# S5 input path reworked: channel-major projection with a DRAM round trip in place of token-major projection and TensorE transposes, and the S5 tables reordered to match

A Trainium2 kernel in Tile, reviewed for correctness before it was run.

## The reference

~~~python
import math
import jax
import jax.numpy as jnp
from jax import lax
import numpy as np
D_MODEL = 1024
BATCH = 1
SEQ = 512
DEPTH = 2
D_MIX = D_MODEL
HEAD_DIM = 64
ATTN_WIDTH = D_MIX // 2
ATTN_HEADS = ATTN_WIDTH // HEAD_DIM
ATTN_KV_HEADS = 2
ATTN_REP = ATTN_HEADS // ATTN_KV_HEADS
ATTN_SCALE = HEAD_DIM ** -0.5
ROPE_DIM = HEAD_DIM // 4
ROPE_THETA = 500000.0
IDX_HEADS = 8
IDX_DIM = HEAD_DIM
IDX_W_SCALE = (IDX_HEADS ** -0.5) * (IDX_DIM ** -0.5)
TOPK_MAX = 256
Q_BLOCK = 128
S5_WIDTH = D_MIX // 4
S5_GROUP_CH = 16
S5_GROUPS = S5_WIDTH // S5_GROUP_CH
S5_STATE = 64
SSD_WIDTH = D_MIX - ATTN_WIDTH - S5_WIDTH
SSD_HEAD_DIM = 64
SSD_HEADS = SSD_WIDTH // SSD_HEAD_DIM
SSD_NGROUPS = 2
SSD_STATE = 64
SSD_CONV = 4
SSD_CHUNK = 128
SSD_XBC = SSD_WIDTH + 2 * SSD_NGROUPS * SSD_STATE
D_FF = 4 * D_MODEL
EPS = 1e-6
IN_SIZES = (ATTN_WIDTH, ATTN_KV_HEADS * HEAD_DIM, ATTN_KV_HEADS * HEAD_DIM,
            IDX_HEADS * IDX_DIM, IDX_DIM, IDX_HEADS,
            S5_WIDTH,
            SSD_WIDTH, SSD_XBC, SSD_HEADS)
N_IN = sum(IN_SIZES)
kernel_name = 'hybrid_dsa_s5_ssd_block'
def _rms(x):
    xf = x.astype(jnp.float32)
    return xf * lax.rsqrt(jnp.mean(xf * xf, axis=-1, keepdims=True) + EPS)
def _rmsnorm(x, g):
    return (_rms(x) * g).astype(x.dtype)
def _split(z, sizes):
    out = []
    start = 0
    for n in sizes:
        out.append(z[..., start:start + n])
        start += n
    return out
def _rope_tables(s):
    pos = jnp.arange(s, dtype=jnp.float32)
    inv_freq = ROPE_THETA ** (-jnp.arange(0, ROPE_DIM, 2, dtype=jnp.float32) / ROPE_DIM)
    ang = pos[:, None] * inv_freq[None, :]
    return jnp.cos(ang), jnp.sin(ang)
def _partial_rope(x, cos, sin):
    half = ROPE_DIM // 2
    x1 = x[..., :half]
    x2 = x[..., half:ROPE_DIM]
    rot = jnp.concatenate([x1 * cos - x2 * sin, x2 * cos + x1 * sin,
                           x[..., ROPE_DIM:].astype(jnp.float32)], axis=-1)
    return rot.astype(x.dtype)
def _gather_rows(table, idx):
    return jax.vmap(lambda t, i: t[i])(table, idx)
def _dsa_mixer(q, k, v, qi, ki, wi, q_g, k_g, ki_g, cos, sin):
    b, s, _ = q.shape
    cos_h, sin_h = cos[:, None, :], sin[:, None, :]
    q = _partial_rope(_rmsnorm(q.reshape(b, s, ATTN_HEADS, HEAD_DIM), q_g), cos_h, sin_h)
    k = _partial_rope(_rmsnorm(k.reshape(b, s, ATTN_KV_HEADS, HEAD_DIM), k_g), cos_h, sin_h)
    v = v.reshape(b, s, ATTN_KV_HEADS, HEAD_DIM)
    qi = _partial_rope(qi.reshape(b, s, IDX_HEADS, IDX_DIM), cos_h, sin_h)
    ki = _partial_rope(_rmsnorm(ki, ki_g), cos, sin)
    wi = wi.astype(jnp.float32) * IDX_W_SCALE
    topk = min(TOPK_MAX, s // 4)
    nb = s // Q_BLOCK
    key_pos = jnp.arange(s, dtype=jnp.int32)
    def blocks(a):
        return a.reshape((b, nb, Q_BLOCK) + a.shape[2:]).swapaxes(0, 1)
    def attend(args):
        q_b, qi_b, wi_b, start = args
        q_pos = start + jnp.arange(Q_BLOCK, dtype=jnp.int32)
        idx_logits = jnp.einsum('bqhd,bsd->bqhs', qi_b, ki).astype(jnp.float32)
        score = jnp.einsum('bqh,bqhs->bqs', wi_b, jax.nn.relu(idx_logits))
        admissible = key_pos[None, :] <= q_pos[:, None]
        score = jnp.where(admissible[None], score, -jnp.inf)
        _, sel = lax.top_k(score, topk)
        valid = sel <= q_pos[None, :, None]
        k_sel = _gather_rows(k, sel)
        v_sel = _gather_rows(v, sel)
        qg = q_b.reshape(b, Q_BLOCK, ATTN_KV_HEADS, ATTN_REP, HEAD_DIM)
        logits = jnp.einsum('bqgrd,bqkgd->bqgrk', qg, k_sel).astype(jnp.float32) * ATTN_SCALE
        logits = jnp.where(valid[:, :, None, None, :], logits, -jnp.inf)
        p = jax.nn.softmax(logits, axis=-1).astype(v_sel.dtype)
        o = jnp.einsum('bqgrk,bqkgd->bqgrd', p, v_sel)
        return o.reshape(b, Q_BLOCK, ATTN_WIDTH)
    starts = jnp.arange(nb, dtype=jnp.int32) * Q_BLOCK
    out = lax.map(attend, (blocks(q), blocks(qi), blocks(wi), starts))
    return out.swapaxes(0, 1).reshape(b, s, ATTN_WIDTH)
def _complex_affine_combine(e1, e2):
    a1r, a1i, b1r, b1i = e1
    a2r, a2i, b2r, b2i = e2
    ar = a2r * a1r - a2i * a1i
    ai = a2r * a1i + a2i * a1r
    br = a2r * b1r - a2i * b1i + b2r
    bi = a2r * b1i + a2i * b1r + b2i
    return (ar, ai, br, bi)
def _s5_mixer(u, lam_re, lam_im, log_step, b_re, b_im, c_re, c_im, d_skip, glu_w, glu_b):
    b, s, _ = u.shape
    uf = u.astype(jnp.float32).reshape(b, s, S5_GROUPS, S5_GROUP_CH)
    step = jnp.exp(log_step.astype(jnp.float32))[:, None]
    lr = lam_re.astype(jnp.float32)
    li = lam_im.astype(jnp.float32)
    mag = jnp.exp(lr * step)
    ab_re = mag * jnp.cos(li * step)
    ab_im = mag * jnp.sin(li * step)
    den = lr * lr + li * li
    cr = ((ab_re - 1.0) * lr + ab_im * li) / den
    ci = (ab_im * lr - (ab_re - 1.0) * li) / den
    bb_re = cr[..., None] * b_re - ci[..., None] * b_im
    bb_im = cr[..., None] * b_im + ci[..., None] * b_re
    bu_re = jnp.einsum('bsgh,gph->bsgp', uf, bb_re)
    bu_im = jnp.einsum('bsgh,gph->bsgp', uf, bb_im)
    a_re = jnp.broadcast_to(ab_re, bu_re.shape)
    a_im = jnp.broadcast_to(ab_im, bu_re.shape)
    _, _, xr, xi = lax.associative_scan(_complex_affine_combine, (a_re, a_im, bu_re, bu_im), axis=1)
    y = jnp.einsum('bsgp,ghp->bsgh', xr, c_re) - jnp.einsum('bsgp,ghp->bsgh', xi, c_im)
    y = y.reshape(b, s, S5_WIDTH) + d_skip * u.astype(jnp.float32)
    y = jax.nn.gelu(y)
    return (y * jax.nn.sigmoid(y @ glu_w + glu_b)).astype(u.dtype)
def _causal_dwconv(x, w, bias):
    out = lax.conv_general_dilated(x, w[:, None, :].astype(x.dtype), window_strides=(1,),
                                   padding=((SSD_CONV - 1, 0),),
                                   dimension_numbers=('NWC', 'WIO', 'NWC'),
                                   feature_group_count=x.shape[-1])
    return out + bias
def _ssd_chunked(x, a_dt, bmat, cmat):
    b, s, h, p = x.shape
    n = bmat.shape[-1]
    c, l = s // SSD_CHUNK, SSD_CHUNK
    x = x.reshape(b, c, l, h, p)
    bmat = bmat.reshape(b, c, l, h, n)
    cmat = cmat.reshape(b, c, l, h, n)
    a = a_dt.reshape(b, c, l, h).transpose(0, 3, 1, 2)
    a_cs = jnp.cumsum(a, axis=-1)
    seg = a_cs[..., :, None] - a_cs[..., None, :]
    causal = jnp.tril(jnp.ones((l, l), dtype=bool))
    decay = jnp.exp(jnp.where(causal, seg, -jnp.inf))
    scores = jnp.einsum('bclhn,bcshn->bhcls', cmat, bmat) * decay
    y_diag = jnp.einsum('bhcls,bcshp->bclhp', scores, x)
    decay_states = jnp.exp(a_cs[..., -1:] - a_cs)
    states = jnp.einsum('bclhn,bhcl,bclhp->bchpn', bmat, decay_states, x)
    chunk_decay = jnp.exp(a_cs[..., -1])
    def step(carry, inp):
        st, dec = inp
        return carry * dec[:, :, None, None] + st, carry
    init = jnp.zeros((b, h, p, n), dtype=x.dtype)
    _, prev = lax.scan(step, init, (states.transpose(1, 0, 2, 3, 4), chunk_decay.transpose(2, 0, 1)))
    prev = prev.transpose(1, 0, 2, 3, 4)
    y_off = jnp.einsum('bclhn,bchpn,bhcl->bclhp', cmat, prev, jnp.exp(a_cs))
    return (y_diag + y_off).reshape(b, s, h, p)
def _ssd_mixer(z, xbc, dt_raw, conv_w, conv_b, dt_bias, a_log, d_skip, norm_g):
    b, s, _ = xbc.shape
    xbc = jax.nn.silu(_causal_dwconv(xbc, conv_w, conv_b))
    xs, bm, cm = _split(xbc, (SSD_WIDTH, SSD_NGROUPS * SSD_STATE, SSD_NGROUPS * SSD_STATE))
    xs = xs.reshape(b, s, SSD_HEADS, SSD_HEAD_DIM).astype(jnp.float32)
    rep = SSD_HEADS // SSD_NGROUPS
    bm = jnp.repeat(bm.reshape(b, s, SSD_NGROUPS, SSD_STATE).astype(jnp.float32), rep, axis=2)
    cm = jnp.repeat(cm.reshape(b, s, SSD_NGROUPS, SSD_STATE).astype(jnp.float32), rep, axis=2)
    dt = jax.nn.softplus((dt_raw + dt_bias).astype(jnp.float32))
    a = -jnp.exp(a_log.astype(jnp.float32))
    y = _ssd_chunked(xs * dt[..., None], dt * a, bm, cm)
    y = y + d_skip[:, None] * xs
    y = y.reshape(b, s, SSD_WIDTH) * jax.nn.silu(z.astype(jnp.float32))
    y = _rms(y.reshape(b, s, SSD_NGROUPS, SSD_WIDTH // SSD_NGROUPS)).reshape(b, s, SSD_WIDTH)
    return (y * norm_g).astype(z.dtype)
def setup_inputs(seed: int = 0) -> dict:
    key = jax.random.key(seed)
    ks = jax.random.split(key, 26)
    f32 = jnp.float32
    def nrm(k, shape, scale):
        return jax.random.normal(k, shape, f32) * scale
    def gain(k, shape):
        return 1.0 + 0.02 * jax.random.normal(k, shape, f32)
    lam_im = jnp.broadcast_to(jnp.pi * jnp.arange(S5_STATE, dtype=f32), (DEPTH, S5_GROUPS, S5_STATE))
    ssd_dt = jnp.exp(jax.random.uniform(ks[18], (DEPTH, SSD_HEADS), f32, math.log(0.001), math.log(0.1)))
    return {
        'x': nrm(ks[0], (BATCH, SEQ, D_MODEL), 1.0),
        'norm_mix_g': gain(ks[1], (DEPTH, D_MODEL)),
        'w_in': nrm(ks[2], (DEPTH, D_MODEL, N_IN), D_MODEL ** -0.5),
        'attn_q_norm_g': gain(ks[3], (DEPTH, HEAD_DIM)),
        'attn_k_norm_g': gain(ks[4], (DEPTH, HEAD_DIM)),
        'idx_k_norm_g': gain(ks[5], (DEPTH, IDX_DIM)),
        's5_lambda_re': -0.5 + 0.01 * jax.random.normal(ks[6], (DEPTH, S5_GROUPS, S5_STATE), f32),
        's5_lambda_im': lam_im + 0.01 * jax.random.normal(ks[7], (DEPTH, S5_GROUPS, S5_STATE), f32),
        's5_log_step': jax.random.uniform(ks[8], (DEPTH, S5_GROUPS), f32, math.log(0.001), math.log(0.1)),
        's5_b_re': nrm(ks[9], (DEPTH, S5_GROUPS, S5_STATE, S5_GROUP_CH), (2 * S5_GROUP_CH) ** -0.5),
        's5_b_im': nrm(ks[10], (DEPTH, S5_GROUPS, S5_STATE, S5_GROUP_CH), (2 * S5_GROUP_CH) ** -0.5),
        's5_c_re': nrm(ks[11], (DEPTH, S5_GROUPS, S5_GROUP_CH, S5_STATE), S5_STATE ** -0.5),
        's5_c_im': nrm(ks[12], (DEPTH, S5_GROUPS, S5_GROUP_CH, S5_STATE), S5_STATE ** -0.5),
        's5_d': nrm(ks[13], (DEPTH, S5_WIDTH), 1.0),
        's5_glu_w': nrm(ks[14], (DEPTH, S5_WIDTH, S5_WIDTH), S5_WIDTH ** -0.5),
        's5_glu_b': nrm(ks[15], (DEPTH, S5_WIDTH), 0.01),
        'ssd_conv_w': nrm(ks[16], (DEPTH, SSD_CONV, SSD_XBC), SSD_CONV ** -0.5),
        'ssd_conv_b': nrm(ks[17], (DEPTH, SSD_XBC), 0.01),
        'ssd_dt_bias': ssd_dt + jnp.log(-jnp.expm1(-ssd_dt)),
        'ssd_a_log': jnp.log(jax.random.uniform(ks[19], (DEPTH, SSD_HEADS), f32, 1.0, 16.0)),
        'ssd_d': 1.0 + 0.01 * jax.random.normal(ks[20], (DEPTH, SSD_HEADS), f32),
        'ssd_norm_g': gain(ks[21], (DEPTH, SSD_WIDTH)),
        'w_out': nrm(ks[22], (DEPTH, D_MIX, D_MODEL), D_MIX ** -0.5),
        'norm_mlp_g': gain(ks[23], (DEPTH, D_MODEL)),
        'w_up': nrm(ks[24], (DEPTH, D_MODEL, D_FF), D_MODEL ** -0.5),
        'w_down': nrm(ks[25], (DEPTH, D_FF, D_MODEL), D_FF ** -0.5),
    }
def reference(x, norm_mix_g, w_in, attn_q_norm_g, attn_k_norm_g, idx_k_norm_g,
              s5_lambda_re, s5_lambda_im, s5_log_step, s5_b_re, s5_b_im, s5_c_re, s5_c_im,
              s5_d, s5_glu_w, s5_glu_b,
              ssd_conv_w, ssd_conv_b, ssd_dt_bias, ssd_a_log, ssd_d, ssd_norm_g,
              w_out, norm_mlp_g, w_up, w_down):
    cos, sin = _rope_tables(x.shape[1])
    for l in range(DEPTH):
        h = _rmsnorm(x, norm_mix_g[l])
        z = h @ w_in[l]
        q, k, v, qi, ki, wi, u5, z_ssd, xbc, dt_raw = _split(z, IN_SIZES)
        attn_out = _dsa_mixer(q, k, v, qi, ki, wi, attn_q_norm_g[l], attn_k_norm_g[l],
                              idx_k_norm_g[l], cos, sin)
        s5_out = _s5_mixer(u5, s5_lambda_re[l], s5_lambda_im[l], s5_log_step[l],
                           s5_b_re[l], s5_b_im[l], s5_c_re[l], s5_c_im[l],
                           s5_d[l], s5_glu_w[l], s5_glu_b[l])
        ssd_out = _ssd_mixer(z_ssd, xbc, dt_raw, ssd_conv_w[l], ssd_conv_b[l], ssd_dt_bias[l],
                             ssd_a_log[l], ssd_d[l], ssd_norm_g[l])
        mix = jnp.concatenate([attn_out, s5_out, ssd_out], axis=-1) @ w_out[l]
        x = x + mix.astype(x.dtype)
        h2 = _rmsnorm(x, norm_mlp_g[l])
        x = x + ((jax.nn.relu(h2 @ w_up[l]) ** 2) @ w_down[l]).astype(x.dtype)
    return x
_first_inputs = setup_inputs
def setup_inputs(seed=0):
    import zlib
    import numpy as np
    out = dict(_first_inputs(seed))
    spreads = {}
    factors = {'attn_q_norm_g': 8.0,
     'attn_k_norm_g': 8.0,
     'idx_k_norm_g': 4.678,
     's5_lambda_re': 64.0,
     's5_lambda_im': 13.147,
     's5_log_step': 15.168,
     's5_b_re': 20.831,
     's5_b_im': 20.119,
     's5_c_re': 23.171,
     's5_c_im': 22.366,
     's5_glu_b': 34.841,
     'ssd_conv_b': 6.525,
     'ssd_d': 24.193,
     'ssd_norm_g': 4.546}
    for name, (base, spread) in spreads.items():
        noise = np.random.default_rng([zlib.crc32(name.encode()), seed]).standard_normal(out[name].shape)
        drawn = base * np.exp(spread * noise) if base else spread * noise
        out[name] = jnp.asarray(drawn.astype(out[name].dtype))
    for name, factor in factors.items():
        out[name] = (out[name] * factor).astype(out[name].dtype)
    return out
_narrow_inputs = setup_inputs
def setup_inputs(seed=0):
    out = dict(_narrow_inputs(seed))
    wider = {'s5_lambda_im': 12.0,
     's5_b_re': 12.0,
     's5_b_im': 12.0,
     's5_c_re': 12.0,
     's5_c_im': 12.0,
     'ssd_a_log': 4.36,
     'ssd_d': 3.66}
    for name, times in wider.items():
        mean = out[name].mean()
        out[name] = (mean + times * (out[name] - mean)).astype(out[name].dtype)
    return out
_drawn_inputs = setup_inputs
def setup_inputs(seed=0):
    import zlib
    import numpy as np
    out = dict(_drawn_inputs(seed))
    spreads = {}
    factors = {'s5_lambda_im': 8.0,
     's5_log_step': 8.0,
     's5_b_re': 8.0,
     's5_b_im': 8.0,
     's5_c_re': 8.0,
     's5_c_im': 8.0}
    for name, (base, spread) in spreads.items():
        noise = np.random.default_rng([zlib.crc32(name.encode()), seed]).standard_normal(out[name].shape)
        drawn = base * np.exp(spread * noise) if base else spread * noise
        out[name] = jnp.asarray(drawn.astype(out[name].dtype))
    for name, factor in factors.items():
        out[name] = (out[name] * factor).astype(out[name].dtype)
    return out
~~~

## The kernel before

This version passed the check below.

Parts that the change does not touch are left out, as marked.

~~~python
import math
from contextlib import ExitStack, nullcontext
import numpy as np
import concourse.bass as bass
import concourse.tile as tile
from concourse import mybir
from concourse._compat import with_exitstack
F32 = mybir.dt.float32
F32R = mybir.dt.float32r
I32 = mybir.dt.int32
AF = mybir.ActivationFunctionType
ALU = mybir.AluOpType
AX = mybir.AxisListType
PSUM = bass.MemoryType.PSUM
P = 128
D = 1024
S = 512
L = 2
NB = S // P
KC = D // P
DH = 64
NH = 8
FF = 4096
EPS = 1e-6
NEG = -1.0e30
SENT = -3.0e38
ATT_SCALE = DH ** -0.5
IDX_SCALE = (NH ** -0.5) * (DH ** -0.5)
# ... lines 29 to 31 left out
GBUFS = {"g": 52, "t": 16}
BANKS = {"m": 4, "a": 4}
EARLY = 2
S5_ON_DVE = True
CONV_ON_ACT = False
_PLAN = {
# ... lines 38 to 51 left out
PLAN = (
# ... lines 53 to 77 left out
WB = (3, 5)
OUTER = {"tok": True, "chan": True}
AHEAD = (3, 1)
# ... lines 81 to 90 left out
NCOL = _n
# ... lines 92 to 97 left out
NROW = _n
# ... lines 99 to 104 left out
NCON = _n
W_SL = {"kv": (0, 332), "qi": (332, 512), "u5": (844, 256), "q": (1100, 512), "z": (1612, 256), "xa": (1868, 256),
# ... lines 107 to 118 left out
class Slabs:
# ... lines 120 to 127 left out
    def load(self, upto):
        for src in self.srcs[len(self.raw):upto]:
# ... lines 130 to 132 left out
            else:
                t = net.wp.tile([P, 512], F32, tag="wraw", name=net.nm("wraw"), bufs=WB[0])
            k, n = src.shape[0] // P, src.shape[1]
            v = t[:, :k * n].rearrange("p (k n) -> p k n", k=k)
            net.nc.sync.dma_start(v, src.rearrange("(k p) n -> p k n", p=P))
            self.raw.append(v)
    def split(self, upto):
        upto = min(upto, len(self.srcs))
        self.load(upto)
        for raw in self.raw[len(self.hl):upto]:
# ... lines 143 to 145 left out
            hi, lo = [net.wp.tile([P, 512], F32R, tag=t, name=net.nm(t), bufs=WB[1])[:, :k * n]
                      .rearrange("p (k n) -> p k n", k=k) for t in ("whi", "wlo")]
            nc.scalar.activation(hi, raw, AF.Copy)
            nc.vector.tensor_tensor(lo, raw, hi.bitcast(F32), ALU.subtract)
            self.hl.append((hi, lo))
    def next(self, n=1):
        self.load(self.i + n + AHEAD[0])
        self.split(self.i + n + AHEAD[1])
        self.i += n
        return self.hl[self.i - n:self.i]
    def take(self, n, tiles, outer):
        if outer:
            for j in range(n):
                hi, lo = self.next()[0]
# ... lines 160 to 163 left out
        for t in range(tiles):
            for j in range(n):
                if t == 0:
                    cur += self.next()
                elif t == tiles - 1:
                    self.load(self.i + AHEAD[0] + j)
                    self.split(self.i + AHEAD[1] + j)
                yield t, j, cur[j][0], cur[j][1]
class Net:
    def __init__(self, ctx, tc, a, taps=None):
        self.tc, self.nc, self.a = tc, tc.nc, a
        self.taps = taps or {}
        e = ctx.enter_context
        self.cp = e(tc.tile_pool(name="cp", bufs=1))
        self.xp = e(tc.tile_pool(name="xp", bufs=1))
        self.wp = e(tc.tile_pool(name="wp", bufs=3))
        self.gp = e(tc.tile_pool(name="gp", bufs=1))
        self.tp = e(tc.tile_pool(name="tp", bufs=1))
        self.kp = e(tc.tile_pool(name="kp", bufs=1))
        self.sp = e(tc.tile_pool(name="sp", bufs=4))
        self.pp = {k: e(tc.tile_pool(name=f"p{k}", bufs=n, space=PSUM)) for k, n in BANKS.items()}
        self.uid = 0
        self.gate = None
    def nm(self, s):
        self.uid += 1
        return f"{s}_{self.uid}"
    def g(self, shape=(P, 512), dt=F32, name="g", tag="g"):
        tag = tag if tag in GBUFS else "g"
        return self.gp.tile(list(shape), dt, tag=tag, name=self.nm(name), bufs=GBUFS[tag])
    def h(self, shape=(P, 512), dt=F32, name="h"):
        return self.g(shape, dt, name, "h")
    def tt(self, shape=(P, 512), dt=F32, name="t"):
        return self.g(shape, dt, name, "t")
    def small(self, n, tag="g"):
        t = self.g(name="scr", tag=tag)
        left = iter(range(512 // n))
        return lambda: (lambda i: t[:, i * n:i * n + n])(next(left))
    def s(self, shape, dt=F32, name="s", bufs=None, tag=None):
        t = tag or name
        return self.sp.tile(list(shape), dt, tag=t, name=self.nm(t), **({"bufs": bufs} if bufs else {}))
    def ps(self, k, shape=(P, 512), name="px"):
        k = k if k in BANKS else "a" if "a" in BANKS else "m"
        return self.pp[k].tile(list(shape), F32, tag=f"p{k}", name=self.nm(name))
    def tap(self, name, t, view=None):
        if name in self.taps:
            self.nc.sync.dma_start(self.taps[name] if view is None else view(self.taps[name]), t)
    def col(self, name, l, i=0, w=1):
        o, n = _cc[name]
# ... lines 212 to 221 left out
    def load(self):
        nc, a = self.nc, self.a
        self.cols = self.cp.tile([P, NCOL], F32, name="cols")
        nc.sync.dma_start(self.cols, a["cols"])
        self.rows = self.cp.tile([P, NROW], F32, name="rows")
        self.cons = self.cp.tile([P, NCON], F32, name="cons")
        self.x = []
        self.slabs = Slabs(self)
        for l in range(L):
            self.add_slabs(l)
        for c in range(KC):
            t = self.xp.tile([P, S], F32, tag=f"x{c}", name=f"x{c}")
            nc.sync.dma_start(t, a["xT"][c * P:(c + 1) * P, :])
            self.x.append(t)
            self.slabs.load(min(3 * c // 2 + 1, EARLY))
            if c == 0:
                nc.sync.dma_start(self.rows, a["rows"].partition_broadcast(P))
        nc.sync.dma_start(self.cons, a["cons"])
        self.load_s5(0)
        self.ident = self.con("ident")
        self.ones = self.con("ones")
        self.triu = self.con("triu")
        self.strl = self.con("strl")
        self.triur = self.cp.tile([P, P], F32R, name="triur")
    def rsqrt(self, y, x, n, eng=None):
        nc = self.nc
        v = eng or nc.vector
# ... lines 249 to 263 left out
    def expacc(self, out, x, t, v):
        M = 12582912.0
# ... lines 266 to 278 left out
    def sincos(self, c, s, th, t, v):
        M = 12582912.0
# ... lines 281 to 302 left out
    def norm_begin(self, gname, l):
        self.nrm = ([None] * KC, [None] * KC, self.g(name="ssq"), gname, l, [])
    def norm_chunk(self, c, squares=True):
        nc = self.nc
        xh, xl, acc, gname, l, done = self.nrm
        gc = self.col(gname, l, c)
        xh[c] = self.g(dt=F32R, name="xh")
        nc.scalar.activation(xh[c], self.x[c], AF.Copy, scale=gc)
        xl[c] = self.g(dt=F32R, name="xl")
        nc.vector.scalar_tensor_tensor(xl[c], self.x[c], gc, xh[c].bitcast(F32), ALU.mult, ALU.subtract)
        if squares:
            self.norm_square(c)
    def norm_square(self, c):
        nc = self.nc
        acc, done = self.nrm[2], self.nrm[5]
        if not done:
            nc.scalar.activation(acc, self.x[c], AF.Square)
        else:
            sq = self.g(name="sq")
            nc.scalar.activation(sq, self.x[c], AF.Square)
            nc.vector.tensor_tensor(acc, acc, sq, ALU.add)
        done.append(c)
    def norm_end(self):
        assert len(self.nrm[5]) == KC
        return self.nrm[:3]
    def token_sums(self, acc, perm=False):
        nc = self.nc
        p = self.ps("a", (P, 4), name="tsum")
        v = acc.rearrange("p (m f) -> p f m", f=4)
        for b in range(NB):
            nc.tensor.matmul(p[:, b:b + 1], v[:, 3 - b, :] if perm else acc[:, b * P:(b + 1) * P], self.ones[:, 0:1],
                             start=True, stop=True)
        ms = self.s([P, 4], tag="ms", bufs=2)
        nc.vector.tensor_scalar(ms, p, 1.0 / D, EPS, ALU.mult, ALU.add)
        return ms
    def bcast_tokens(self, colv, k):
        nc = self.nc
        p = self.ps(k, name="bct")
        for b in range(NB):
            nc.tensor.matmul(p[:, b * P:(b + 1) * P], colv[:, b:b + 1].to_broadcast([P, P]), self.ident, start=True, stop=True)
        return p
    def add_slabs(self, l):
        a = self.a
        out = []
        for k in PLAN[l]["w_order"]:
            c0, n = W_SL[k]
            rows = P if n > 256 else 2 * P
            out.append([a["w_in"][l][r:r + rows, c0:c0 + n] for r in range(0, D, rows)])
        if l == 0:
            kv, x = out[:2]
            out[:2] = [[t for j in range(4) for t in (kv[2 * j], kv[2 * j + 1], x[j])]]
        self.slabs.add(("in", l), [t for o in out for t in o])
        def square(w, r0, r1):
            return [w[r:r + 2 * P, c:c + 256] for c in range(0, D, 256) for r in range(r0, r1, 2 * P)]
        rows = {"att": (0, 512), "s5": (512, 768), "ssd": (768, 1024)}
        for part in PLAN[l]["out"]:
            self.slabs.add((part, l), square(a["w_out"][l], rows[part[0]][0], rows[part[-1]][1]))
        self.slabs.add(("mlp", l), [t for q in range(0, FF, D)
                                    for w in (a["w_up"][l][:, q:q + D], a["w_down"][l][q:q + D]) for t in square(w, 0, D)])
    def mm3(self, p, lh, ll, rh, rl, first, last):
        nc = self.nc
        nc.tensor.matmul(p, lh, rh, start=first, stop=False)
        nc.tensor.matmul(p, lh, rl, start=False, stop=False)
        nc.tensor.matmul(p, ll, rh, start=False, stop=last)
    def gemm_tok(self, ps, xh, xl, slabs, sls):
        nk = len(xh)
        n = slabs.srcs[slabs.i].shape
        per = n[0] // P
        cost = 3 * per * (0.024 + 0.000375 * n[1])
        pt = {}
        for t, j, wh, wl in slabs.take(nk // per, len(sls), OUTER["tok"]):
            if j == 0:
                pt[t] = ps()
            p = pt[t]
            for i in range(per):
                k = j * per + i
                self.mm3(p, xh[k][:, sls[t]], xl[k][:, sls[t]], wh[:, i], wl[:, i], k == 0, k == nk - 1)
            yield cost, (t, p) if k == nk - 1 else None
    def gemm_chan(self, ps, slabs, xh, xl):
        nk = len(xh)
        pt = {}
        for t, j, wh, wl in slabs.take(nk // 2, 2, OUTER["chan"]):
            if j == 0:
                pt[t] = ps()
            p = pt[t]
            c = slice(t * P, (t + 1) * P)
            for i in range(2):
                k = 2 * j + i
                self.mm3(p, wh[:, i, c], wl[:, i, c], xh[k], xl[k], k == 0, k == nk - 1)
            yield 1.3, (t, p) if k == nk - 1 else None
    def s5_small(self):
# ... lines 394 to 403 left out
        keep = lambda k: self.cp.tile([P, n], F32, name=f"s5{k}")
# ... lines 405 to 448 left out
        X, Y = [self.cp.tile([P, n, 9], F32, name=f"s5{k}") for k in "XY"]
# ... lines 450 to 463 left out
        for k in range(8):
# ... lines 465 to 470 left out
            if k >= 2:
                self.rot.append((cc, ss))
        yield 4.0
    def load_s5(self, l):
        nc, a = self.nc, self.a
        bc = [self.tp.tile([P, 2, G5, 16], F32, tag=f"s5bc{i}", name=self.nm("s5bc")) for i in range(2)]
        for i in range(2):
            nc.sync.dma_start(bc[i], a["s5bc"][:, l, 2 * i:2 * i + 2])
        dd = self.s([16, G5], tag="s5dd", bufs=1)
        nc.sync.dma_start(dd, a["s5_d"][l])
        self.s5in = bc, dd
    def s5_tables(self, l, t):
        for k in ("b0", "BPT", "COS", "SIN", "CA", "M"):
            t[k] = []
        if l == 0:
            for c in self.s5_small():
                yield self.pace["tab"] * c
        nc, a = self.nc, self.a
        pool = nc.gpsimd
        X, Y = [t[:, l * G5:(l + 1) * G5] for t in self.pw]
# ... lines 491 to 498 left out
        pt = lambda: self.tp.tile([P, 512], F32, tag="pt", name=self.nm("pt"), bufs=2)
        bb = self.tt([P, 2] + sh[1:], name="bb")
        bbr, bbi = bb[:, 0], bb[:, 1]
        v = eng("b")
        t0 = pt()[:, :256].rearrange("p (g h) -> p g h", h=16)
        v.tensor_tensor(bbr, bre, bcol(cr), ALU.mult)
        v.tensor_tensor(t0, bim, bcol(ci), ALU.mult)
        v.tensor_tensor(bbr, bbr, t0, ALU.subtract)
        t1 = pt()[:, :256].rearrange("p (g h) -> p g h", h=16)
        v.tensor_tensor(bbi, bim, bcol(cr), ALU.mult)
        v.tensor_tensor(t1, bre, bcol(ci), ALU.mult)
        v.tensor_tensor(bbi, bbi, t1, ALU.add)
        def outer(v, out, u, w, u2, w2, gs, d0, d1):
            nd = d1 - d0
            shp = [P, 4, nd, 16]
            bu = lambda t: t[:, gs].unsqueeze(2).to_broadcast(shp)
            bw = lambda t: t[:, gs, d0:d1].unsqueeze(3).to_broadcast(shp)
            t = pt()[:, :4 * nd * 16].rearrange("p (g d h) -> p g d h", g=4, d=nd)
            v.tensor_tensor(out, bu(u), bw(w), ALU.mult)
            v.tensor_tensor(t, bu(u2), bw(w2), ALU.mult)
            v.tensor_tensor(out, out, t, ALU.add)
        for q in range(4):
            v = eng(f"B{q}")
            gs = slice(4 * q, 4 * q + 4)
            b0 = self.s([P, 4, 1, 16], tag=f"s5b0{q}", bufs=1)
            outer(v, b0, bbr, X, bbi, Y, gs, 0, 1)
            BPp = self.tt([P, 4, 8, 16], name="BPp")
            outer(v, BPp, bbr, X, bbi, Y, gs, 1, 9)
            p = self.ps(self.bank["sB"], name="s5B")
            for j in range(4):
                nc.tensor.transpose(p[:, j * P:(j + 1) * P], BPp[:, j].rearrange("p d h -> p (d h)"), self.ident)
            bpt = self.tt([P, 4, P], name="BPT")
            nc.scalar.activation(bpt.rearrange("p g n -> p (g n)"), p, AF.Copy)
            t["b0"].append(b0)
            t["BPT"].append(bpt)
            yield self.pace["tab"] * 5.0
        for hf in range(2):
            v = eng(f"R{hf}")
            gs = slice(l * G5 + 8 * hf, l * G5 + 8 * hf + 8)
            cos = self.tt([P, 8, C5], name="COS")
            sin = self.tt([P, 8, C5], name="SIN")
            v.memset(cos[:, :, 0:1], 1.0)
            v.memset(sin[:, :, 0:1], 0.0)
            k = 1
            for j in range(6):
                ck, sk = [t[:, gs].unsqueeze(2).to_broadcast([P, 8, k]) for t in self.rot[j]]
                tmp = lambda: pt()[:, :8 * k].rearrange("p (g k) -> p g k", g=8)
                for out, op, f0, f1 in ((cos, ALU.subtract, ck, sk), (sin, ALU.add, sk, ck)):
# ... lines 547 to 550 left out
                k *= 2
            t["COS"].append(cos)
            t["SIN"].append(sin)
            yield self.pace["tab"] * 13.0
        pool.tensor_scalar(bc[1], bc[1], self.tab_("sg"), None, ALU.mult)
        for q in range(4):
            v = eng(f"C{q}")
            gs = slice(4 * q, 4 * q + 4)
            ca = self.tt([P, 4, 8, 16], name="CA")
            outer(v, ca, cre, X, cim, Y, gs, 0, 8)
            p = self.ps(self.bank["sst"], (16, 4, 8, 16), name="s5st")
            for j in range(4):
                nc.tensor.matmul(p[:, j].rearrange("p d h -> p (d h)"), t["b0"][q][:, j, 0], ca[:, j].rearrange("p d h -> p (d h)"),
                                 start=True, stop=True)
            strip = self.tt([16, 4, 8, 16], name="strip")
            nc.scalar.activation(strip, p, AF.Copy)
            sh = [16, 4, 16]
            d = pt()[:16, :64].rearrange("p (g h) -> p g h", g=4)
            pool.tensor_tensor(d, self.ident[:16, :16].unsqueeze(1).to_broadcast(sh), dd[:, gs].unsqueeze(2).to_broadcast(sh), ALU.mult)
            pool.tensor_tensor(strip[:, :, 0], strip[:, :, 0], d, ALU.add)
            m = self.tt([P, 4, P], name="M5")
            pool.memset(m, 0.0)
            for i in range(8):
                r = (7 - i) * 16
                nc.sync.dma_start(m[r:r + 16, :, i * 16:], strip[:, :, 0:8 - i].rearrange("p g d h -> p g (d h)"))
            t["CA"].append(ca)
            t["M"].append(m)
            yield self.pace["tab"] * 5.0
    def s5(self, l, tab, usb, out):
        nc = self.nc
        v = nc.vector
        h0, h1 = slice(0, 64), slice(64, 128)
        glw = self.h([P, 2, 256], name="glw")
        nc.sync.dma_start(glw, self.a["s5_glu_w"][l].rearrange("(k p) n -> p k n", p=P))
        U = [self.h([P, 8, C5], name="U5") for _ in range(2)]
        for q4 in range(4):
            p = self.ps(self.bank["sU"], (64, 4, P), name="s5U")
            for j in range(4):
                nc.tensor.transpose(p[:, j], usb[q4 // 2][:, (4 * q4 + j) % 8].rearrange("p b h -> p (b h)"), self.ident)
            pv = p.rearrange("p g (c e) -> p g c e", e=2)
            o = slice(4 * (q4 % 2), 4 * (q4 % 2) + 4)
            nc.scalar.activation(U[q4 // 2][0:64, o], pv[:, :, :, 1], AF.Copy)
            nc.scalar.activation(U[q4 // 2][64:128, o], pv[:, :, :, 0], AF.Copy)
            yield self.pace["s5"] * 1.0
        hb = [self.h([P, 8, C5], name="sv") for _ in range(2)]
        hw = [self.h([P, 8, C5], name="svs") for _ in range(2)]
        for q in range(4):
            while len(tab["BPT"]) <= q:
                yield None
            p = self.ps(self.bank["sv"], (P, 4, P), name="s5v")
            for j in range(4):
                gi = 4 * q + j
                gr = min(gi % 8, 6)
                nc.tensor.matmul(p[:, j], tab["BPT"][q][:, j], U[gi // 8][:, gr:gr + 2].rearrange("p g c -> p (g c)"), start=True, stop=True)
            for j0, j1, off in ([(0, 4, 0)] if q % 2 == 0 else [(0, 3, 0), (3, 4, C5)]):
                src = p[:, j0:j1, off:off + C5]
                o = slice(4 * (q % 2) + j0, 4 * (q % 2) + j1)
                nc.scalar.activation(hb[q // 2][:, o], src, AF.Copy)
                nc.scalar.activation(hw[q // 2][h0, o], src[h1], AF.Copy)
                nc.scalar.activation(hw[q // 2][h1, o], src[h0], AF.Copy)
            yield self.pace["s5"] * 1.5
        X = [self.h([P, 8, C5], name="X5") for _ in range(2)]
        for hf in range(2):
            while len(tab["SIN"]) <= hf:
                yield None
            nc.vector.memset(X[hf][:, :, 0:1], 0.0)
            cs, sn = tab["COS"][hf], tab["SIN"][hf]
            vv, vs = hb[hf], hw[hf]
            v.tensor_tensor(vv, vv, cs, ALU.mult)
            v.tensor_tensor(vs, vs, sn, ALU.mult)
            v.tensor_tensor(vv, vv, vs, ALU.add)
            w = self.h([P, 8, C5], name="sw")
            for gi in range(8):
                m = self.m8[:, l * G5 + 8 * hf + gi:l * G5 + 8 * hf + gi + 1].to_broadcast([P, C5])
                v.tensor_tensor_scan(w[:, gi], m, vv[:, gi], 0.0, ALU.mult, ALU.add)
            ws = self.h([P, 8, C5], name="sws")
            nc.scalar.activation(ws[h0], w[h1], AF.Copy)
            nc.scalar.activation(ws[h1], w[h0], AF.Copy)
            v.tensor_tensor(w, w, cs, ALU.mult)
            v.tensor_tensor(ws, ws, sn, ALU.mult)
            v.tensor_tensor(X[hf][:, :, 1:], w[:, :, :C5 - 1], ws[:, :, :C5 - 1], ALU.subtract)
            yield self.pace["s5"] * 6.0
        ysb = [self.h([P, 4, P], name="ysb") for _ in range(2)]
        for q in range(2):
            while len(tab["M"]) < 4:
                yield None
            p = self.ps(self.bank["sy"], name="s5y")
            for j in range(4):
                for hf in range(2):
                    qq, gi = 2 * hf + q, 4 * q + j
                    o = p[64 * hf:64 * hf + 64, j * P:(j + 1) * P]
                    nc.tensor.matmul(o, U[hf][:, gi], tab["M"][qq][:, j], start=True, stop=False)
                    nc.tensor.matmul(o, X[hf][:, gi], tab["CA"][qq][:, j].rearrange("p d h -> p (d h)"), start=False, stop=True)
            pv = p.rearrange("p (g j h) -> p g j h", g=4, j=T5)
            for jh in range(2):
                o = ysb[jh][:, :, q * 64:q * 64 + 64]
                nc.scalar.activation(o.rearrange("p j (g h) -> p g j h", g=4), pv[:, :, 4 * jh:4 * jh + 4], AF.Copy)
            yield self.pace["s5"] * 4.0
        gg = []
        for jh in range(2):
            p = self.ps(self.bank["st"], (P, 4, 2, C5), name="s5yT")
            for j in range(4):
                nc.tensor.transpose(p[:, j].rearrange("p f c -> p (f c)"), ysb[jh][:, j], self.ident)
# ... lines 654 to 682 left out
    def ssd(self, l, r_, out):
# ... lines 684 to 724 left out
        for m in (0, 1, 2, 3) if self.plan["w_order"].index("xa") < self.plan["w_order"].index("xb") else (2, 3, 0, 1):
# ... lines 726 to 741 left out
            else:
                CT = [self.h(name="CT") for _ in range(2)]
# ... lines 744 to 747 left out
        BT = xc[2]
# ... lines 749 to 879 left out
    def attn_keys(self, l, ksb, rt):
# ... lines 881 to 887 left out
        KH = self.kp.tile([P, 3, S], F32R, tag="kh", name=self.nm("kh"))
        KL = self.kp.tile([P, 3, S], F32R, tag="kl", name=self.nm("kl"))
# ... lines 890 to 953 left out
    def attend(self, b, qT, K, mask, nrs, ah, al):
# ... lines 955 to 978 left out
        for kb in range(b + 1):
            pts = []
            for g_ in range(2):
                p = self.ps(self.bank["pT"], (P, 4, P), name="pTp")
                for r in range(4):
                    nc.tensor.transpose(p[:, r], es[4 * g_ + r][:, kb * P:(kb + 1) * P], self.ident)
                pt = self.g([P, 4, P], name="pT")
                nc.scalar.activation(pt, p, AF.Copy)
                pts.append(pt)
            for g_ in range(2):
                nc.tensor.matmul(po[g_ * 64:g_ * 64 + 64], self.vt[:, kb, g_], pts[g_], start=kb == 0, stop=kb == b)
            yield self.pace["att"] * 2.2
        bs = slice(b * P, (b + 1) * P)
        for r in range(4):
            nc.scalar.activation(ah[r][:, bs], po[:, r], AF.Copy)
            v.tensor_tensor(al[r][:, bs], po[:, r], ah[r][:, bs].bitcast(F32), ALU.subtract)
    def merge(self, name, streams):
# ... lines 996 to 998 left out
        def step(i):
            if i not in live:
                return True
            self.tc.cur_priority -= prio[i]
            held = len(streams[i]) > 2 and streams[i][2] == "prep"
# ... lines 1004 to 1006 left out
            except StopIteration:
                live.discard(i)
                c = True
            self.tc.cur_priority += prio[i]
            return c
        clock = [s[1] for s in streams]
        while live:
            for i in sorted(live, key=lambda i: clock[i]):
                c = step(i)
                if i not in live:
                    break
                if c is not None:
                    clock[i] += c
                    break
                rest = [clock[j] for j in live if j != i]
                clock[i] = max(clock[i], min(rest))
    def trunk_in(self, l, r):
        nc = self.nc
        v = nc.vector
        slabs = self.slabs
        flat = lambda t: t.rearrange("p h d -> p (h d)")
        r["qi"] = {}
        ksb2 = [self.g([P, 2, 3, 64], name="ksb") for _ in range(2)]
        ksb = [ksb2[b // 2][:, b % 2] for b in range(NB)]
        self.vt = self.g([P, NB, 2, 64], name="vt")
        wd = self.s([P, NB, 12], tag="wd", bufs=1)
        def rstd():
            if "rstd" not in r:
                ms = self.token_sums(self.nrm[2])
                r["rstd"] = self.s([P, 4], tag="rstd", bufs=2)
                self.rsqrt(r["rstd"], ms, 4)
            return r["rstd"]
        def done(k, i, p):
            if k == "u5":
                if "usb" not in r:
                    msp = self.token_sums(self.nrm[2], True)
                    r["rsp"] = self.s([P, 4], tag="rsp", bufs=1)
                    self.rsqrt(r["rsp"], msp, 4)
                    r["usb"] = [self.h([P, 8, NB, 16], name="usb") for _ in range(2)]
                for hf in range(2):
                    nc.scalar.activation(r["usb"][hf][:, :, i], p[:, hf * P:(hf + 1) * P].rearrange("p (g h) -> p g h", h=16),
                                         AF.Copy, scale=r["rsp"][:, i:i + 1])
            elif k[0] in "xz":
                if "rb" not in r:
                    rs = rstd()
                    r["rb"] = self.g(name="rb")
                    nc.scalar.activation(r["rb"], self.bcast_tokens(rs, "a"), AF.Copy)
                t = self.g(name=k)
                if k[0] == "x":
                    v.tensor_tensor(t, p, r["rb"], ALU.mult)
                    r["xbc"][(0 if k == "xa" else 2) + i] = t
                else:
                    v.scalar_tensor_tensor(t, p, 0.5, r["rb"], ALU.mult, ALU.mult)
                    r["z"].append(t)
            else:
                b = i + 1 if k == "qi" else i
                sc = rstd()[:, b:b + 1]
                if k == "kv":
                    nc.scalar.activation(flat(ksb[b]), p[:, :192], AF.Copy, scale=sc)
                    nc.scalar.activation(flat(self.vt[:, b]), p[:, 192:320], AF.Copy, scale=sc)
                    nc.scalar.activation(wd[:, b], p[:, 320:332], AF.Copy, scale=sc)
                else:
                    t = self.g([P, NH, 64], name=k)
                    nc.scalar.activation(flat(t), p, AF.Copy, scale=sc)
                    r.setdefault(k, {})[b] = t
        def end(k):
            if k == "kv":
                v.tensor_scalar(wd[:, :, 0:8], wd[:, :, 0:8], IDX_SCALE, None, ALU.mult)
                r["wi"], r["dt"], r["ksb"] = wd[:, :, 0:8], wd[:, :, 8:12], ksb
            if k == "u5":
                r["u5"] = True
        order = self.plan["w_order"]
        if l == 0:
            self.norm_begin("gmix", 0)
            xh, xl = self.nrm[:2]
            self.rt = self.rope_tables(0)
            pk = [self.ps("m", (P, 332), name="pm") for _ in range(NB)]
            px = [self.ps("a", name="pm") for _ in range(2)]
            for c in range(KC):
                self.norm_chunk(c, False)
                wh, wl = slabs.next()[0]
                for b in range(NB):
                    t = slice(b * P, (b + 1) * P)
                    self.mm3(pk[b], xh[c][:, t], xl[c][:, t], wh[:, 0], wl[:, 0], c == 0, c == KC - 1)
                if c % 2:
                    wh, wl = slabs.next()[0]
                    for m in range(2):
                        for i in range(2):
                            t = slice(m * P, (m + 1) * P)
                            self.mm3(px[m], wh[:, i, t], wl[:, i, t], xh[c - 1 + i], xl[c - 1 + i], c + i == 1, c + i == KC)
                self.norm_square(c)
                yield self.pace["w"] * 2.8
            for k, n, p in ((order[0], NB, pk), (order[1], 2, px)):
                for i in range(n):
                    done(k, i, p[i])
                end(k)
            self.params()
            yield 0.0
            order = order[2:]
        xh, xl, acc = self.norm_end()
        for k in order:
            n = W_SL[k][1]
            bank = self.bank["w_" + k]
            pm = lambda: self.ps(bank, name="pm")[:, :n]
            if k[0] in "xz":
                gemm = self.gemm_chan(lambda: self.ps(bank, name="pm"), slabs, xh, xl)
            elif k == "u5":
                gemm = self.gemm_tok(pm, xh, xl, slabs, [slice(3 - b, S, 4) for b in range(NB)])
            else:
                gemm = self.gemm_tok(pm, xh, xl, slabs, [slice(b * P, (b + 1) * P) for b in range(k == "qi", NB)])
            for cost, d in gemm:
                if d:
                    done(k, *d)
                yield self.pace["w"] * cost
            end(k)
    def keys(self, l, r):
        while "ksb" not in r:
            yield None
        yield self.start["key"]
        r["K"] = yield from self.attn_keys(l, r["ksb"], self.rt)
        for b in (1, 2, 3):
            while b not in r["qi"]:
                yield None
            yield from self.index_scores(b, r["qi"][b], r["K"], r["wi"][:, b], r["acc"])
    def select(self, r):
        for bl in self.plan["top"]:
            while any(b not in r["acc"] for b in bl):
                yield None
            yield self.start["top"]
            yield from self.topk_masks({b: r["acc"][b] for b in bl})
            for b in bl:
                r["mask"][b] = r["acc"][b]
    def attention(self, l, r):
        nc = self.nc
        while len(r.get("q", ())) < NB or "K" not in r:
            yield None
        yield self.start["att"]
# ... lines 1144 to 1146 left out
        for b in range(NB):
            self.head_ms(qms[:, b], q[b], NH)
            yield self.pace["q"] * 0.7
        self.rsqrt(qrs.rearrange("p b h -> p (b h)"), qms.rearrange("p b h -> p (b h)"), NB * NH)
        nc.vector.tensor_scalar(qrs, qrs, -ATT_SCALE, None, ALU.mult)
        ah = [self.g(dt=F32R, name="mh") for _ in range(4)]
        al = [self.g(dt=F32R, name="ml") for _ in range(4)]
        for b in range(NB):
            self.rope_q(q[b], *rt[2][b])
            qT = self.transpose_heads(q[b])
            yield self.pace["q"] * 2.5
            while b not in r["mask"]:
                yield None
            yield from self.attend(b, qT, r["K"], r["mask"][b], qrs[:, b], ah, al)
        for i in range(4):
            self.tap(f"at_{l}_{i}", ah[i].bitcast(F32)); self.tap(f"atl_{l}_{i}", al[i].bitcast(F32))
        r["mix"]["att"] = list(zip(ah, al))
    def recurrent(self, l, r, which):
        if which == "s5":
            while "u5" not in r or (self.plan["serial"] == "ssd" and "ssd" not in r["mix"]):
                yield None
            out = []
            yield self.start["s5"]
            yield from self.s5(l, self.tab, r["usb"], out)
        else:
            while not r["xbc"] or (self.plan["serial"] == "s5" and "s5" not in r["mix"]):
                yield None
            out = []
            yield self.start["ssd"]
            yield from self.ssd(l, r, out)
        r["mix"][which] = out
    def mixers(self, l):
        self.plan = PLAN[l]
        self.pace, self.start, self.bank = [self.plan[k] for k in ("pace", "start", "bank")]
        r = {"xbc": {}, "z": [], "mix": {}, "acc": {}, "mask": {0: self.con("cb")}}
        streams = [(self.trunk_in(l, r), 0.0, "w"), (self.keys(l, r), 0.0, "key"), (self.select(r), 0.0, "top"),
                   (self.attention(l, r), 0.0, "att"), (self.recurrent(l, r, "s5"), 0.0, "s5"),
                   (self.recurrent(l, r, "ssd"), 0.0, "ssd")]
        streams += [(self.out_proj(l, r["mix"], part), 0.0, "out") for part in self.plan["out"]]
        self.outs = [0] * KC
        if l == 0:
            self.tab = {k: [] for k in ("BPT", "SIN", "M")}
            streams.append((self.s5_tables(0, self.tab), self.start["tab"], "tab"))
        self.merge(f"mix{l}", streams)
    def out_proj(self, l, mix, part):
        nc = self.nc
        slabs = self.slabs
        while any(k not in mix for k in part) or not slabs.turn((part, l)):
            yield None
        yield self.start["out"]
        mh, ml = [[m[i] for k in part for m in mix[k]] for i in range(2)]
        for j in range(4):
            for cost, d in self.gemm_chan(lambda: self.ps("m", name="pm"), slabs, mh, ml):
                if d:
                    c = 2 * j + d[0]
# ... lines 1202 to 1209 left out
    def mlp(self, l):
        nc, a = self.nc, self.a
        v = nc.vector
        plan = [(q, up, j) for q in range(4) for up in (True, False) for j in range(4)]
        slabs = self.slabs
        xh, xl, acc = self.norm_end()
        ms = self.token_sums(acc)
        r2 = self.s([P, 4], tag="r2", bufs=1)
        v.reciprocal(r2, ms)
        rb = self.g(name="r2b")
        nc.scalar.activation(rb, self.bcast_tokens(r2, "a"), AF.Copy)
        if l + 1 < L:
            self.gate = nc.gpsimd.tensor_copy(self.s([P, 4], tag="gate", bufs=1), r2)
        for q, up, j in plan:
            if up and j == 0:
                uh, ul = [], []
            for cost, d in self.gemm_chan(lambda: self.ps("m", name="pm"), slabs, *((xh, xl) if up else (uh, ul))):
                if d and up:
                    p = d[1]
# ... lines 1229 to 1255 left out
    def params(self):
# ... lines 1257 to 1260 left out
        self.hconvw = self.cp.tile([P, L * n], F32, name="hconvw")
        v.tensor_scalar(self.hconvw, self.cols[:, o:o + L * n], 0.5, None, ALU.mult)
        o, n = _cc["convb"]
        self.hconvb = self.cp.tile([P, L * n], F32, name="hconvb")
        v.tensor_scalar(self.hconvb, self.cols[:, o:o + L * n], 0.5, None, ALU.mult)
        o, n = _rr["alog"]
        self.aneg = self.cp.tile([P, L, n], F32, name="aneg")
# ... lines 1268 to 1285 left out
@with_exitstack
def hybrid_decoder_kernel(ctx: ExitStack, tc: tile.TileContext, aps: dict, taps=None, stop=None):
    Net(ctx, tc, aps, taps).run(stop)
def _constants():
# ... lines 1290 to 1348 left out
def kernel(**inputs):
# ... lines 1350 to 1354 left out
    aps = {k: nc.dram_tensor(f"in_{k}_dram", v.shape, mybir.dt.from_np(v.dtype), kind="ExternalInput").ap()
           for k, v in lay.items()}
    aps["out"] = nc.dram_tensor("out_0_dram", (D, S), F32, kind="ExternalOutput").ap()
# ... lines 1358 to 1362 left out
~~~

## The change

The S5 scan needs each input group laid out as (position inside an 8-token chunk, channel) on partitions and chunk on the free axis. The projection `u5` now uses the same channel-major GEMM as the `x` and `z` slabs. One VectorE multiply applies the token norm and regroups the tokens, and two DMAs through a DRAM tile move the result into `U`. This removes the permuted token sums, the second rsqrt, sixteen TensorE transposes per layer and their PSUM copies. Partitions change from (d h) to (h d), so that the DRAM read collapses to a single partition stride, and `BPp` and `M5` are reordered to agree.

~~~diff
--- before.py
+++ after.py
@@ -180,8 +180,9 @@
         self.gp = e(tc.tile_pool(name="gp", bufs=1))
         self.tp = e(tc.tile_pool(name="tp", bufs=1))
         self.kp = e(tc.tile_pool(name="kp", bufs=1))
         self.sp = e(tc.tile_pool(name="sp", bufs=4))
+        self.dp = e(tc.tile_pool(name="dp", bufs=2, space=bass.MemoryType.DRAM))
         self.pp = {k: e(tc.tile_pool(name=f"p{k}", bufs=n, space=PSUM)) for k, n in BANKS.items()}
         self.uid = 0
         self.gate = None
     def nm(self, s):
@@ -324,15 +325,13 @@
         done.append(c)
     def norm_end(self):
         assert len(self.nrm[5]) == KC
         return self.nrm[:3]
-    def token_sums(self, acc, perm=False):
+    def token_sums(self, acc):
         nc = self.nc
         p = self.ps("a", (P, 4), name="tsum")
-        v = acc.rearrange("p (m f) -> p f m", f=4)
         for b in range(NB):
-            nc.tensor.matmul(p[:, b:b + 1], v[:, 3 - b, :] if perm else acc[:, b * P:(b + 1) * P], self.ones[:, 0:1],
-                             start=True, stop=True)
+            nc.tensor.matmul(p[:, b:b + 1], acc[:, b * P:(b + 1) * P], self.ones[:, 0:1], start=True, stop=True)
         ms = self.s([P, 4], tag="ms", bufs=2)
         nc.vector.tensor_scalar(ms, p, 1.0 / D, EPS, ALU.mult, ALU.add)
         return ms
     def bcast_tokens(self, colv, k):
@@ -521,13 +520,13 @@
             v = eng(f"B{q}")
             gs = slice(4 * q, 4 * q + 4)
             b0 = self.s([P, 4, 1, 16], tag=f"s5b0{q}", bufs=1)
             outer(v, b0, bbr, X, bbi, Y, gs, 0, 1)
-            BPp = self.tt([P, 4, 8, 16], name="BPp")
-            outer(v, BPp, bbr, X, bbi, Y, gs, 1, 9)
+            BPp = self.tt([P, 4, 16, 8], name="BPp")
+            outer(v, BPp.rearrange("p g h d -> p g d h"), bbr, X, bbi, Y, gs, 1, 9)
             p = self.ps(self.bank["sB"], name="s5B")
             for j in range(4):
-                nc.tensor.transpose(p[:, j * P:(j + 1) * P], BPp[:, j].rearrange("p d h -> p (d h)"), self.ident)
+                nc.tensor.transpose(p[:, j * P:(j + 1) * P], BPp[:, j].rearrange("p h d -> p (h d)"), self.ident)
             bpt = self.tt([P, 4, P], name="BPT")
             nc.scalar.activation(bpt.rearrange("p g n -> p (g n)"), p, AF.Copy)
             t["b0"].append(b0)
             t["BPT"].append(bpt)
@@ -570,29 +569,18 @@
             pool.tensor_tensor(strip[:, :, 0], strip[:, :, 0], d, ALU.add)
             m = self.tt([P, 4, P], name="M5")
             pool.memset(m, 0.0)
             for i in range(8):
-                r = (7 - i) * 16
-                nc.sync.dma_start(m[r:r + 16, :, i * 16:], strip[:, :, 0:8 - i].rearrange("p g d h -> p g (d h)"))
+                nc.sync.dma_start(m[7 - i::8, :, i * 16:], strip[:, :, 0:8 - i].rearrange("p g d h -> p g (d h)"))
             t["CA"].append(ca)
             t["M"].append(m)
             yield self.pace["tab"] * 5.0
-    def s5(self, l, tab, usb, out):
+    def s5(self, l, tab, U, out):
         nc = self.nc
         v = nc.vector
         h0, h1 = slice(0, 64), slice(64, 128)
         glw = self.h([P, 2, 256], name="glw")
         nc.sync.dma_start(glw, self.a["s5_glu_w"][l].rearrange("(k p) n -> p k n", p=P))
-        U = [self.h([P, 8, C5], name="U5") for _ in range(2)]
-        for q4 in range(4):
-            p = self.ps(self.bank["sU"], (64, 4, P), name="s5U")
-            for j in range(4):
-                nc.tensor.transpose(p[:, j], usb[q4 // 2][:, (4 * q4 + j) % 8].rearrange("p b h -> p (b h)"), self.ident)
-            pv = p.rearrange("p g (c e) -> p g c e", e=2)
-            o = slice(4 * (q4 % 2), 4 * (q4 % 2) + 4)
-            nc.scalar.activation(U[q4 // 2][0:64, o], pv[:, :, :, 1], AF.Copy)
-            nc.scalar.activation(U[q4 // 2][64:128, o], pv[:, :, :, 0], AF.Copy)
-            yield self.pace["s5"] * 1.0
         hb = [self.h([P, 8, C5], name="sv") for _ in range(2)]
         hw = [self.h([P, 8, C5], name="svs") for _ in range(2)]
         for q in range(4):
             while len(tab["BPT"]) <= q:
@@ -1036,24 +1024,23 @@
                 r["rstd"] = self.s([P, 4], tag="rstd", bufs=2)
                 self.rsqrt(r["rstd"], ms, 4)
             return r["rstd"]
         def done(k, i, p):
-            if k == "u5":
-                if "usb" not in r:
-                    msp = self.token_sums(self.nrm[2], True)
-                    r["rsp"] = self.s([P, 4], tag="rsp", bufs=1)
-                    self.rsqrt(r["rsp"], msp, 4)
-                    r["usb"] = [self.h([P, 8, NB, 16], name="usb") for _ in range(2)]
-                for hf in range(2):
-                    nc.scalar.activation(r["usb"][hf][:, :, i], p[:, hf * P:(hf + 1) * P].rearrange("p (g h) -> p g h", h=16),
-                                         AF.Copy, scale=r["rsp"][:, i:i + 1])
-            elif k[0] in "xz":
+            if k[0] in "xzu":
                 if "rb" not in r:
                     rs = rstd()
                     r["rb"] = self.g(name="rb")
                     nc.scalar.activation(r["rb"], self.bcast_tokens(rs, "a"), AF.Copy)
                 t = self.g(name=k)
-                if k[0] == "x":
+                if k[0] == "u":
+                    v.tensor_tensor(t.rearrange("p (d c) -> p d c", d=T5)[:, ::-1], p.rearrange("p (c d) -> p d c", d=T5),
+                                    r["rb"].rearrange("p (c d) -> p d c", d=T5), ALU.mult)
+                    dr = self.dp.tile([P, T5, C5], F32, tag="u5", name=self.nm("u5d"), bufs=2)
+                    nc.sync.dma_start(dr, t.rearrange("p (d c) -> p d c", d=T5))
+                    u = self.h([P, 8, C5], name="U5")
+                    nc.sync.dma_start(u, dr.rearrange("(g h) d c -> (h d) g c", h=16))
+                    r.setdefault("U", []).append(u)
+                elif k[0] == "x":
                     v.tensor_tensor(t, p, r["rb"], ALU.mult)
                     r["xbc"][(0 if k == "xa" else 2) + i] = t
                 else:
                     v.scalar_tensor_tensor(t, p, 0.5, r["rb"], ALU.mult, ALU.mult)
@@ -1107,12 +1094,10 @@
         for k in order:
             n = W_SL[k][1]
             bank = self.bank["w_" + k]
             pm = lambda: self.ps(bank, name="pm")[:, :n]
-            if k[0] in "xz":
+            if k[0] in "xzu":
                 gemm = self.gemm_chan(lambda: self.ps(bank, name="pm"), slabs, xh, xl)
-            elif k == "u5":
-                gemm = self.gemm_tok(pm, xh, xl, slabs, [slice(3 - b, S, 4) for b in range(NB)])
             else:
                 gemm = self.gemm_tok(pm, xh, xl, slabs, [slice(b * P, (b + 1) * P) for b in range(k == "qi", NB)])
             for cost, d in gemm:
                 if d:
@@ -1166,9 +1151,9 @@
             while "u5" not in r or (self.plan["serial"] == "ssd" and "ssd" not in r["mix"]):
                 yield None
             out = []
             yield self.start["s5"]
-            yield from self.s5(l, self.tab, r["usb"], out)
+            yield from self.s5(l, self.tab, r["U"], out)
         else:
             while not r["xbc"] or (self.plan["serial"] == "s5" and "s5" not in r["mix"]):
                 yield None
             out = []
~~~

## The check

The check is the build for the chip, then a run in the instruction-level simulator with its race detector on. The run must end, and the outputs must be finite and agree with the reference within bounds. The ways it can end:

A. it passes
B. a data race: two accesses to the same memory (SBUF, PSUM or DRAM) that nothing orders, a PSUM bank conflict among them
C. a semaphore race: a wait that different increments can meet, or an increment or clear that is not ordered with a wait and can change what the wait sees
D. deadlock or hang: instructions wait on each other for ever, whether the build finds the cycle, the simulator stops, or the run times out
E. NaN or inf turns up in an output or on the way
F. wrong values: finite, but they differ from the reference by more than the check allows
G. a read of memory that was never written or still holds another tile's data, or an access out of bounds
H. the build refuses the kernel: no space, an operand or instruction that the hardware rules do not allow, or a check of the builder such as low-precision accumulation
I. the chip stops the program with an error

## The review, before the run

**Layout of U.** The sizes follow from the code: T5 = 8, C5 = 64, and 8 groups of 16 channels per 128-channel tile.
- The old path placed `pv[..., 1]` on rows 0–63 and `pv[..., 0]` on rows 64–127, with token phase 3−b. Row d·16+h therefore held token 8c+7−d.
- The new multiply reads `p.rearrange("p (c d) -> p d c")`, which is token 8c+d, and writes it to `[:, ::-1]`. So t[p, d, c] holds token 8c+7−d.
- The read `"(g h) d c -> (h d) g c"` then gives row h·8+d, group g, chunk c. The token and channel are the same as before and only the row order differs.

**DRAM view.** In a contiguous [128, 8, 64] tile, h has stride 512 and d has stride 64. Since 512 = 8·64, (h d) merges to stride 64, count 128. Group stride is 8192 and c has stride 1, so this is a legal three-dimension pattern with 256-byte runs.

**Consumers of U.**
- `BPp` is now [P, 4, 16, 8], written through a (g d h) view and transposed as (h d), so BPT rows match U. The output keeps three free dims, as the broadcast inputs already had.
- `M5`: the old rows (7−i)·16+h become h·8+(7−i), which is `m[7 - i::8]`. It has 16 rows for every i from 0 to 7, in the same order as the strip's partitions. The memset covers the rest.
- `CA`, `b0`, `strip` and the output columns do not involve U's row order.

**Ordering.** Write `dr`, then read `dr`, is a RAW through a pool tile, so Tile places the wait. The Trainium skill's "DMA: Bandwidth & Descriptors" page says that sharing a queue would not order them, so this tracking is necessary. The DRAM tag has 2 buffers and 2 tiles per layer. `r["u5"]` is set in `end(k)`, after both U tiles are appended. `gemm_chan` finishes t = 0 and then t = 1, so `U[0]` and `U[1]` are in group order.

**Slabs and PSUM.** `u5` is 256 wide, so its slabs are [256, 256] and number four, as `gemm_chan` expects for nk = 8. It holds 2 PSUM tiles where the token form held 4. VectorE takes one PSUM input (`p`) and one SBUF input (`rb`).

**Slots of tag g (52).**
- Two `usb` tiles waiting for s5 become two `U5` tiles waiting for s5, and s5 no longer holds both pairs at its start.
- `t` dies at its store.
- `rb` may live longer, but `ssq` no longer has to survive until a second token sum. Peak demand is about equal or lower.
- The merge clock shifts slightly because four s5 yields are gone, which leaves a small slot risk.

**Numerics.** `rb` holds the same rstd that the x slabs already use. The GEMM terms are the same three products. The new row order only changes the summation order inside later matmuls.

**Doubtful places.**
- `[:, ::-1]` is a negative step on an engine output. It asks the slicer to accept it, and dependency tracking to cover offsets 448 down to 0 correctly. The VectorE page treats step ±1 as ordinary, but here the −64 step is on an outer dim. A refusal would be H; a mistracked extent would be B or G.
- `m[7 - i::8]` is a DMA destination stepping 8 partitions. The skill's "SBUF" page limits compute operands to one-row steps, while for DMAs the concern is later dims stepping partitions. Here the step is in dim 0. If tracking uses a bounding box, the eight DMAs merely serialise. The memset before them and the matmul after them overlap under any reading.

The reversed write into `t` deserves the least trust, with the stepped DMA next. The layout algebra closes on every consumer.

A 0.69, B 0.05, C 0.01, D 0.05, E 0.01, F 0.05, G 0.04, H 0.09, I 0.01.

Forecast: A.

## The result

The version passed the check. It also gave the right result on a Trainium2 chip.

## Which parts matter

Each of these was run through the same check:

- the change without its part at lines 328 to 529 (from `def token_sums(self, acc, perm=False):`) of the kernel before: passed the check

## Why

The change depends on one layout agreement. `U` now has partition row h·8+d, where d counts back from the end of an 8-token chunk, and every table contracted with `U` must use the same row order.

**Values of U.** The multiply reads `p.rearrange("p (c d) -> p d c", d=T5)`, token 8c+d, and writes through `[:, ::-1]`. Slot d of `t` therefore holds token 8c+7−d, the token order of the old row d·16+h. The read `"(g h) d c -> (h d) g c"` merges cleanly because h has stride 512 = 8·64. Omitting `[:, ::-1]` would reverse the tokens inside every chunk (not run).

**Round trip.** `nc.sync.dma_start(dr, ...)` writes a pool tile and `nc.sync.dma_start(u, dr.rearrange(...))` reads it back. The Trainium skill's page "DMA: Bandwidth & Descriptors" says that two DMAs on one queue are not ordered. The order comes from the dependency between accesses to the tile `dr`, for which the completion wait is generated. The race detector reported nothing. Raw DRAM addresses outside that tracking would have lost this order (not run).

**M5.** The DMA into `m[7 - i::8, :, i * 16:]` fills rows h·8+7−i, 16 of them for each i from 0 to 7. Row h·8+7−i of `U` is token 8c+i, and the delay-0 part of `strip` goes to output column block i. The old rows (7−i)·16+h would pair tokens and channels wrongly (not run).

**BPT.** `BPp` becomes [P, 4, 16, 8] and is transposed as `"p h d -> p (h d)"`, so its rows also match `U`. By algebra this edit is needed. Yet the version without the part at lines 328 to 529 passed. That part holds the `token_sums` cleanup, which no remaining caller depends on, and the `BPp` reorder. Without it, BPT rows are (d h) while `U` rows are (h d).

The reference suggests why this goes unseen. `s5_log_step` is drawn between log 0.001 and log 0.1, about −6.9 to −2.3, then multiplied by 15.168 and by 8. That is roughly −838 to −279, and its exponential is 0 in fp32. With `step` = 0, `mag` is 1, `ab_re` is 1 and `ab_im` is 0. Then `cr` and `ci` are 0, and so are `bb_re`, `bb_im` and the whole state.

In the reference S5 thus reduces, before the gelu and gate, to `d_skip * u`. If the kernel's tables also vanish, BPT is zero in any row order. Only the diagonal added to `strip[:, :, 0]` carries the signal, and it travels through `M5`. So the passing runs exercise the `U` layout and the M5 rows, but hardly the BPT row order.

**Slots and PSUM.** Two `U5` tiles replace two `usb` tiles waiting for S5, and two PSUM outputs replace four in the projection. The build and run ended, so the altered merge order found slots and banks.

**Not settled.** The tolerance is not printed. The lines that form `step`, the powers and the rotations in the kernel are left out, so an exactly zero BPT is inferred from the reference. No run with a live S5 state is shown, and none gives the time gained.

## On a chip

The version was also run on a Trainium2 chip and gave the right result, so the reversed output step, the DMA destination stepping 8 partitions and the DRAM round trip worked there. The write-then-read through DRAM, where the wait on the completion semaphore orders the two, also gave the right values there. The chip run's inputs are not shown; with the printed ones, the reference code makes the S5 state zero there too.

## The review in hindsight

The forecast A was right. The deciding step was the index algebra: "t[p, d, c] holds token 8c+7−d", then the new row order carried into each consumer. For M5 it was "the old rows (7−i)·16+h become h·8+(7−i)", with 16 rows checked for every i. Tying the order of the `dr` accesses to tile tracking and not to the shared queue was also right. The two doubtful access patterns, the reversed write and the stepped DMA, both proved legal.

One real gap is in the numerics. The review does not ask how far BPT and M5 are exposed to the comparison, and it does not look at the magnitudes in `setup_inputs`. The two factors on `s5_log_step`, 15.168 and 8.0, make `step` underflow to zero in the reference, so a wrong BPT row order had little chance to surface as F. The pass of the run without lines 328 to 529 agrees with this. The review's statement about `BPp` is correct as algebra, but the pass does not confirm it.

The slot estimate, "Peak demand is about equal or lower", was argued by comparison and not counted against the 52 slots. The pass shows that the slots sufficed, not how the peak changed.

## What to carry to other kernels

When a change reorders the partition rows of a matmul operand, write the row index as a formula and check it in every table contracted with that operand. Then push the test's input scales through the reference to see which of those tables are nonzero: here a pairing that is wrong by algebra still passed, and a step size that underflows in the reference is the likely reason. For a relayout through DRAM, make sure the read waits on the write's completion, since a shared queue does not order them.
